# adaLN modulation GEMV: from column-wise accumulation plus ones-matmul to row-wise multiply-and-accumulate, with a re-laid-out weight array and re-used FFN buffers

A Trainium2 kernel in Tile, reviewed for correctness before it was run.

## The reference

~~~python
import math
import jax
import jax.numpy as jnp
from jax import lax
import numpy as np
D_MODEL = 2048
BATCH = 1
SEQ = 512
DEPTH = 1
CHUNK = 64
N_MIXERS = 2
N_RWKV = (DEPTH + N_MIXERS - 1) // N_MIXERS
N_MAMBA = DEPTH // N_MIXERS
RWKV_HEAD = 64
RWKV_HEADS = D_MODEL // RWKV_HEAD
LORA_DECAY = 96
LORA_ICLR = 96
LORA_VALUE = 64
LORA_GATE = 256
GN_EPS = 64e-5
SSM_INNER = 2 * D_MODEL
SSM_HEAD = 64
SSM_HEADS = SSM_INNER // SSM_HEAD
SSM_GROUPS = 8
SSM_HPG = SSM_HEADS // SSM_GROUPS
SSM_STATE = 128
SSM_CONV = 4
SSM_BC = SSM_GROUPS * SSM_STATE
SSM_CONV_DIM = SSM_INNER + 2 * SSM_BC
SSM_PROJ = SSM_INNER + SSM_CONV_DIM + SSM_HEADS
FFN_HIDDEN = 5504
FFN_CONV = 3
RMS_EPS = 1e-6
N_MOD = 6
kernel_name = "rwkv7_mamba2_convffn_sandwich_adaln_trunk"
def _rms(x, g):
    xf = x.astype(jnp.float32)
    y = xf * lax.rsqrt(jnp.mean(xf * xf, axis=-1, keepdims=True) + RMS_EPS)
    return (y * g).astype(x.dtype)
def _token_shift(x):
    return jnp.pad(x, ((0, 0), (1, 0), (0, 0)))[:, :-1]
def _causal_dwconv(x, w, b):
    width, ch = w.shape
    y = lax.conv_general_dilated(x, w[:, None, :], window_strides=(1,), padding=[(width - 1, 0)],
                                 dimension_numbers=("NWC", "WIO", "NWC"), feature_group_count=ch)
    return y + b
def _rwkv7_scan(r, decay, k, v, a_vec, b_vec):
    bsz, _, nh, hd = r.shape
    xs = tuple(jnp.moveaxis(t, 1, 0) for t in (r, decay, k, v, a_vec, b_vec))
    def step(state, inp):
        r_t, w_t, k_t, v_t, a_t, b_t = inp
        sa = jnp.einsum("bhvk,bhk->bhv", state, a_t)
        state = (state * w_t[:, :, None, :] + sa[..., None] * b_t[:, :, None, :]
                 + v_t[..., None] * k_t[:, :, None, :])
        return state, jnp.einsum("bhvk,bhk->bhv", state, r_t)
    s0 = jnp.zeros((bsz, nh, hd, hd), jnp.float32)
    _, y = lax.scan(step, s0, xs)
    return jnp.moveaxis(y, 0, 1)
def _rwkv7_mix(h, v_first, mu, w_rkv, w0, w1, w2, a0, a1, a2, v_lora, g1, g2,
               k_k, k_a, r_k, ln_w, ln_b, w_o):
    bsz, seq, d = h.shape
    xx = _token_shift(h) - h
    x_rkv = h[None] + xx[None] * mu[:3, None, None, :]
    r, k, v = jnp.einsum("nbtd,nde->nbte", x_rkv, w_rkv)
    xw = h + xx * mu[3]
    xa = h + xx * mu[4]
    xg = h + xx * mu[5]
    w = -jax.nn.softplus(-(w0 + jnp.tanh(xw @ w1) @ w2)) - 0.5
    decay = jnp.exp(-jnp.exp(w.astype(jnp.float32)))
    a = jax.nn.sigmoid(a0 + (xa @ a1) @ a2)
    g = jax.nn.sigmoid(xg @ g1) @ g2
    if v_first is None:
        v_first = v
    else:
        v0, v1, v2 = v_lora
        v = v + (v_first - v) * jax.nn.sigmoid(v0 + (x_rkv[2] @ v1) @ v2)
    heads = lambda t: t.astype(jnp.float32).reshape(bsz, seq, RWKV_HEADS, RWKV_HEAD)
    kk = heads(k * k_k)
    kk = kk * lax.rsqrt(jnp.maximum(jnp.sum(kk * kk, axis=-1, keepdims=True), 1e-24))
    k = k * (1 + (a - 1) * k_a)
    rh, kh, vh, ah = heads(r), heads(k), heads(v), heads(a)
    y = _rwkv7_scan(rh, heads(decay), kh, vh, -kk, kk * ah)
    mean = jnp.mean(y, axis=-1, keepdims=True)
    var = jnp.mean(jnp.square(y - mean), axis=-1, keepdims=True)
    y = (y - mean) * lax.rsqrt(var + GN_EPS)
    y = y * ln_w.reshape(RWKV_HEADS, RWKV_HEAD) + ln_b.reshape(RWKV_HEADS, RWKV_HEAD)
    y = y + jnp.sum(rh * kh * r_k, axis=-1, keepdims=True) * vh
    y = y.reshape(bsz, seq, d).astype(h.dtype) * g
    return y @ w_o, v_first
def _ssd_scan(xdt, adt, bm, cm):
    bsz, seq = xdt.shape[:2]
    nc = seq // CHUNK
    def chunks(t):
        return jnp.moveaxis(t.reshape(bsz, nc, CHUNK, *t.shape[2:]), 1, 0)
    mask = jnp.tril(jnp.ones((CHUNK, CHUNK), bool))[None, :, :, None, None]
    def step(state, inp):
        x_c, a_c, b_c, c_c = inp
        acs = jnp.cumsum(a_c, axis=1)
        seg = acs[:, :, None] - acs[:, None, :]
        lmat = jnp.exp(jnp.where(mask, seg, -jnp.inf))
        cb = jnp.einsum("blgn,bsgn->blsg", c_c, b_c)
        y = jnp.einsum("blsg,blsgr,bsgrp->blgrp", cb, lmat, x_c)
        y = y + jnp.einsum("blgn,bgrpn->blgrp", c_c, state) * jnp.exp(acs)[..., None]
        w_end = jnp.exp(acs[:, -1:] - acs)
        state = (state * jnp.exp(acs[:, -1])[..., None, None]
                 + jnp.einsum("blgn,blgr,blgrp->bgrpn", b_c, w_end, x_c))
        return state, y
    s0 = jnp.zeros((bsz, SSM_GROUPS, SSM_HPG, SSM_HEAD, SSM_STATE), jnp.float32)
    _, y = lax.scan(step, s0, (chunks(xdt), chunks(adt), chunks(bm), chunks(cm)))
    return jnp.moveaxis(y, 0, 1).reshape(bsz, seq, SSM_GROUPS, SSM_HPG, SSM_HEAD)
def _mamba2_mix(h, w_in, conv_w, conv_b, dt_bias, a_log, d_skip, norm_w, w_out):
    bsz, seq, _ = h.shape
    zxbcdt = h @ w_in
    z = zxbcdt[..., :SSM_INNER]
    xbc = zxbcdt[..., SSM_INNER:SSM_INNER + SSM_CONV_DIM]
    dt = zxbcdt[..., SSM_INNER + SSM_CONV_DIM:]
    xbc = jax.nn.silu(_causal_dwconv(xbc, conv_w, conv_b)).astype(jnp.float32)
    xs = xbc[..., :SSM_INNER].reshape(bsz, seq, SSM_GROUPS, SSM_HPG, SSM_HEAD)
    bm = xbc[..., SSM_INNER:SSM_INNER + SSM_BC].reshape(bsz, seq, SSM_GROUPS, SSM_STATE)
    cm = xbc[..., SSM_INNER + SSM_BC:].reshape(bsz, seq, SSM_GROUPS, SSM_STATE)
    dt = jax.nn.softplus(dt.astype(jnp.float32) + dt_bias).reshape(bsz, seq, SSM_GROUPS, SSM_HPG)
    a = -jnp.exp(a_log.astype(jnp.float32)).reshape(SSM_GROUPS, SSM_HPG)
    y = _ssd_scan(xs * dt[..., None], a * dt, bm, cm)
    y = y + xs * d_skip.reshape(SSM_GROUPS, SSM_HPG, 1)
    y = y.reshape(bsz, seq, SSM_INNER) * jax.nn.silu(z.astype(jnp.float32))
    y = _rms(y, norm_w).astype(h.dtype)
    return y @ w_out
def _conv_ffn(h, w_in, conv_w, conv_b, w_out):
    u = _causal_dwconv(h @ w_in, conv_w, conv_b)
    gate, val = jnp.split(u, 2, axis=-1)
    return (jax.nn.silu(gate) * val) @ w_out
def setup_inputs(seed: int = 0) -> dict:
    key = jax.random.key(seed)
    ks = iter(jax.random.split(key, 64))
    nrm = lambda shape, scale: scale * jax.random.normal(next(ks), shape, jnp.float32)
    uni = lambda shape, lo, hi: jax.random.uniform(next(ks), shape, jnp.float32, lo, hi)
    d = D_MODEL
    sd = d ** -0.5
    nv = max(N_RWKV - 1, 0)
    dt0 = jnp.exp(uni((N_MAMBA, SSM_HEADS), math.log(1e-3), math.log(1e-1)))
    return {
        "x": nrm((BATCH, SEQ, d), 1.0),
        "c": nrm((BATCH, d), 1.0),
        "ada_w": nrm((d, N_MOD * d), 0.5 * sd),
        "ada_b": nrm((N_MOD * d,), 0.02),
        "ada_table": nrm((DEPTH, N_MOD * d), 0.1),
        "norm_mix_pre": 1.0 + nrm((DEPTH, d), 0.1),
        "norm_mix_post": 1.0 + nrm((DEPTH, d), 0.1),
        "norm_ffn_pre": 1.0 + nrm((DEPTH, d), 0.1),
        "norm_ffn_post": 1.0 + nrm((DEPTH, d), 0.1),
        "rwkv_mu": uni((N_RWKV, 6, d), 0.0, 1.0),
        "rwkv_w_rkv": nrm((N_RWKV, 3, d, d), sd),
        "rwkv_w0": uni((N_RWKV, d), -6.0, -1.0),
        "rwkv_w1": nrm((N_RWKV, d, LORA_DECAY), sd),
        "rwkv_w2": nrm((N_RWKV, LORA_DECAY, d), 0.5 * LORA_DECAY ** -0.5),
        "rwkv_a0": nrm((N_RWKV, d), 0.1),
        "rwkv_a1": nrm((N_RWKV, d, LORA_ICLR), sd),
        "rwkv_a2": nrm((N_RWKV, LORA_ICLR, d), 0.5 * LORA_ICLR ** -0.5),
        "rwkv_v0": 1.0 + nrm((nv, d), 0.1),
        "rwkv_v1": nrm((nv, d, LORA_VALUE), sd),
        "rwkv_v2": nrm((nv, LORA_VALUE, d), 0.5 * LORA_VALUE ** -0.5),
        "rwkv_g1": nrm((N_RWKV, d, LORA_GATE), sd),
        "rwkv_g2": nrm((N_RWKV, LORA_GATE, d), LORA_GATE ** -0.5),
        "rwkv_k_k": 0.85 + nrm((N_RWKV, d), 0.05),
        "rwkv_k_a": 1.0 + nrm((N_RWKV, d), 0.05),
        "rwkv_r_k": nrm((N_RWKV, RWKV_HEADS, RWKV_HEAD), 0.1),
        "rwkv_ln_w": 1.0 + nrm((N_RWKV, d), 0.1),
        "rwkv_ln_b": nrm((N_RWKV, d), 0.01),
        "rwkv_w_o": nrm((N_RWKV, d, d), sd),
        "ssm_w_in": nrm((N_MAMBA, d, SSM_PROJ), sd),
        "ssm_conv_w": nrm((N_MAMBA, SSM_CONV, SSM_CONV_DIM), SSM_CONV ** -0.5),
        "ssm_conv_b": nrm((N_MAMBA, SSM_CONV_DIM), 0.01),
        "ssm_dt_bias": dt0 + jnp.log(-jnp.expm1(-dt0)),
        "ssm_a_log": jnp.log(uni((N_MAMBA, SSM_HEADS), 1.0, 16.0)),
        "ssm_d": 1.0 + nrm((N_MAMBA, SSM_HEADS), 0.1),
        "ssm_norm": 1.0 + nrm((N_MAMBA, SSM_INNER), 0.1),
        "ssm_w_out": nrm((N_MAMBA, SSM_INNER, d), SSM_INNER ** -0.5),
        "ffn_w_in": nrm((DEPTH, d, 2 * FFN_HIDDEN), sd),
        "ffn_conv_w": nrm((DEPTH, FFN_CONV, 2 * FFN_HIDDEN), FFN_CONV ** -0.5),
        "ffn_conv_b": nrm((DEPTH, 2 * FFN_HIDDEN), 0.01),
        "ffn_w_out": nrm((DEPTH, FFN_HIDDEN, d), FFN_HIDDEN ** -0.5),
    }
def reference(x, c, ada_w, ada_b, ada_table, norm_mix_pre, norm_mix_post, norm_ffn_pre,
              norm_ffn_post, rwkv_mu, rwkv_w_rkv, rwkv_w0, rwkv_w1, rwkv_w2, rwkv_a0, rwkv_a1,
              rwkv_a2, rwkv_v0, rwkv_v1, rwkv_v2, rwkv_g1, rwkv_g2, rwkv_k_k, rwkv_k_a, rwkv_r_k,
              rwkv_ln_w, rwkv_ln_b, rwkv_w_o, ssm_w_in, ssm_conv_w, ssm_conv_b, ssm_dt_bias,
              ssm_a_log, ssm_d, ssm_norm, ssm_w_out, ffn_w_in, ffn_conv_w, ffn_conv_b, ffn_w_out):
    mod = jax.nn.silu(c) @ ada_w + ada_b
    v_first = None
    for layer in range(DEPTH):
        sh_m, sc_m, g_m, sh_f, sc_f, g_f = jnp.split((mod + ada_table[layer])[:, None, :], N_MOD, axis=-1)
        h = _rms(x, norm_mix_pre[layer]) * (1 + sc_m) + sh_m
        idx = layer // N_MIXERS
        if layer % N_MIXERS == 0:
            v_lora = None if idx == 0 else (rwkv_v0[idx - 1], rwkv_v1[idx - 1], rwkv_v2[idx - 1])
            y, v_first = _rwkv7_mix(h, v_first, rwkv_mu[idx], rwkv_w_rkv[idx], rwkv_w0[idx],
                                    rwkv_w1[idx], rwkv_w2[idx], rwkv_a0[idx], rwkv_a1[idx],
                                    rwkv_a2[idx], v_lora, rwkv_g1[idx], rwkv_g2[idx],
                                    rwkv_k_k[idx], rwkv_k_a[idx], rwkv_r_k[idx],
                                    rwkv_ln_w[idx], rwkv_ln_b[idx], rwkv_w_o[idx])
        else:
            y = _mamba2_mix(h, ssm_w_in[idx], ssm_conv_w[idx], ssm_conv_b[idx], ssm_dt_bias[idx],
                            ssm_a_log[idx], ssm_d[idx], ssm_norm[idx], ssm_w_out[idx])
        x = x + g_m * _rms(y, norm_mix_post[layer])
        h = _rms(x, norm_ffn_pre[layer]) * (1 + sc_f) + sh_f
        f = _conv_ffn(h, ffn_w_in[layer], ffn_conv_w[layer], ffn_conv_b[layer], ffn_w_out[layer])
        x = x + g_f * _rms(f, norm_ffn_post[layer])
    return x
_drawn_inputs = setup_inputs
def setup_inputs(seed=0):
    import zlib
    import numpy as np
    out = dict(_drawn_inputs(seed))
    spreads = {}
    factors = {'rwkv_w1': 4.448, 'rwkv_w2': 4.392, 'rwkv_a0': 4.04, 'rwkv_ln_b': 8.0, 'ffn_conv_b': 8.0}
    for name, (base, spread) in spreads.items():
        noise = np.random.default_rng([zlib.crc32(name.encode()), seed]).standard_normal(out[name].shape)
        drawn = base * np.exp(spread * noise) if base else spread * noise
        out[name] = jnp.asarray(drawn.astype(out[name].dtype))
    for name, factor in factors.items():
        out[name] = (out[name] * factor).astype(out[name].dtype)
    return out
~~~

## The kernel before

This version passed the check below.

Parts that the change does not touch are left out, as marked.

~~~python
from contextlib import ExitStack, nullcontext
import numpy as np
import concourse.bacc as bacc
import concourse.bass as bass
import concourse.tile as tile
from concourse import mybir
from concourse.bass_utils import run_bass_kernel_spmd
F32 = mybir.dt.float32
F32R = mybir.dt.float32r
AF = mybir.ActivationFunctionType
ALU = mybir.AluOpType
T = 512
P = 128
HD = 64
NC = T // HD
CH = 8
NL, NF = 6, 3
NP = 1
HS = (slice(0, T // 2), slice(T // 2, T))
ALL = slice(0, T)
KAPPA = float(np.exp(-0.5))
RMS_EPS = 1e-6
GN_EPS = 64e-5
VEC_D = ["b0", "b1", "b2", "b3", "b4", "b5", "t0", "t1", "t2", "t3", "t4", "t5", "npre", "npost", "fpre", "fpost",
         "mu0", "mu1", "mu2", "mu3", "mu4", "mu5", "w0", "a0", "kk", "ka", "rk", "lnw", "lnb", "c"]
VI = {n: i for i, n in enumerate(VEC_D)}
class Cfg:
    def __init__(self, D, F, LW, LA, LG):
        self.D, self.F, self.LW, self.LA, self.LG = D, F, LW, LA, LG
        self.KT = D // P
        self.FT = F // P
        self.GT = LG // P
        u, mid = plan(self)
        self.mid = len(u) // CH
        self.units = u + mid + [None] * 0
        self.fo = self.mid + len(mid) // CH
        self.units += rows_out(self)
        self.nchunks = -(-len(self.units) // CH)
def out_passes(kt):
    sizes = []
    while kt:
        sizes.append(min(kt, 6 if kt > 4 else 4))
        kt -= sizes[-1]
    return sizes
# ... lines 45 to 48 left out
def out_order(ft, n):
    fs = out_rows(ft)
    e = ft - min(ft, 3)
    return [(f, i) for f in fs[:e] for i in range(n)] + [(f, i) for i in range(n) for f in fs[e:]]
def plan(g):
    KT, FT, GT = g.KT, g.FT, g.GT
    u = []
    nv0 = min(3, KT - 2) if KT > 2 else 0
    for kt in range(KT):
        u += [("w1", kt, 0), ("a1", kt, 0)] + [("g1", kt, j) for j in range(GT)]
# ... lines 59 to 82 left out
    for j in range(NF, NF + NP):
        u += [("fi", kt, q * FT + j) for q in (0, 1) for kt in range(KT)]
    u += [None] * (-len(u) % CH)
    mid = [("fi", kt, q * FT + j) for j in range(NF + NP, FT) for q in (0, 1) for kt in range(KT)]
    return u, mid
# ... lines 88 to 94 left out
def consts():
    i = np.arange(P)
    col = {}
    parts = []
    def add(name, a):
        col[name] = (sum(p.shape[1] for p in parts), a.shape[1])
        parts.append(a.astype(np.float32))
    h, m = i // HD, i % HD
    j = np.arange(HD)
# ... lines 104 to 119 left out
CONST, CCOL = consts()
def body(ctx, tc, g, ap):
    nc = tc.nc
    KT, FT, GT, D = g.KT, g.FT, g.GT, g.D
    V, S, G, PE = nc.vector, nc.scalar, nc.gpsimd, nc.tensor
    PSUM, DRAM = bass.MemoryType.PSUM, bass.MemoryType.DRAM
    cp = ctx.enter_context(tc.tile_pool(name="cp", bufs=1))
    wp = ctx.enter_context(tc.tile_pool(name="wp", bufs=1))
    pp = ctx.enter_context(tc.tile_pool(name="pp", bufs=1, space=PSUM))
    dp = ctx.enter_context(tc.tile_pool(name="dp", bufs=1, space=DRAM))
    def bank(i, shape=(P, T)):
        return pp.tile(list(shape), F32, tag=f"b{i}", name=f"bk{i}")
    def dram(name, shape):
        return dp.tile(list(shape), F32, tag=name, name=name)
    vec = cp.tile([P, len(VEC_D), KT], F32, name="vec")
    S.dma_start(vec, ap["vec"])
    fvec = cp.tile([P, 4, 2 * FT], F32, name="fvec")
    S.dma_start(fvec, ap["fvec"])
    ones = cp.tile([P, P], F32, name="ones")
# ... lines 139 to 141 left out
    eps_r = cp.tile([P, 1], F32, name="eps_r")
    V.memset(eps_r, RMS_EPS)
    eps_g = cp.tile([P, 1], F32, name="eps_g")
    V.memset(eps_g, GN_EPS)
    bt = cp.tile([P, 6, KT], F32, name="bt")
    V.tensor_tensor(bt, vec[:, 0:6, :], vec[:, 6:12, :], ALU.add)
    oka = cp.tile([P, KT], F32, name="oka")
    V.tensor_scalar(oka, vec[:, VI["ka"], :], -1.0, 1.0, ALU.mult, ALU.add)
    csig = cp.tile([P, KT], F32, name="csig")
    csi = S.activation(csig, vec[:, VI["c"], :], AF.Sigmoid)
    cs = cp.tile([P, KT], F32, name="cs")
    V.tensor_tensor(cs, csig, vec[:, VI["c"], :], ALU.mult)
    shm = cp.tile([P, KT], F32, name="shm")
    sm = cp.tile([P, KT], F32, name="sm")
    mods = {q: cp.tile([P, KT], F32, name=f"mod{q}") for q in (2, 3, 4, 5)}
    wst = {"load": 0, "split": 0, "use": 0, "raw": {}, "half": {}, "pool": 0, "end": g.mid}
    def w_load():
# ... lines 159 to 161 left out
        r = wp.tile([P, CH * P], F32, tag="wr", name="wr", bufs=3)
# ... lines 163 to 165 left out
    def w_split():
# ... lines 167 to 172 left out
        hi = wp.tile([P, n], F32R, tag="wh", name="wh", bufs=4)
        lo = wp.tile([P, n], F32R, tag="wl", name="wl", bufs=4)
# ... lines 175 to 203 left out
    def drain(*gens):
        while any(s in sides for s in gens):
            tick()
    def behind(on=True):
        return tc.issue_after(wst["last"].ins) if on else nullcontext()
    def mm3(out, key, x, start, stop, m=P, kp=P, cs=ALL):
# ... lines 210 to 215 left out
    def split(pool, src, tag, bufs, parts=P):
        hi = pool.tile([P, T], F32R, tag=tag + "h", name=tag + "h", bufs=bufs)
        lo = pool.tile([P, T], F32R, tag=tag + "l", name=tag + "l", bufs=bufs)
# ... lines 219 to 221 left out
    def rstd(pool, acc, b, name):
        ps = bank(b)
        PE.matmul(ps, ones, acc, start=True, stop=True)
        r = pool.tile([P, T], F32, tag=name, name=name)
# ... lines 226 to 235 left out
    XB = KT + 1
    xp = ctx.enter_context(tc.tile_pool(name="xp", bufs=1))
    early = ExitStack()
    kp_ = early.enter_context(tc.tile_pool(name="kcp", bufs=1))
    split_at = CCOL["m1"][0]
    cst = [kp_.tile([P, split_at], F32, name="cst"), None]
# ... lines 242 to 245 left out
    lp = early.enter_context(tc.tile_pool(name="lp", bufs=1))
# ... lines 247 to 255 left out
    hp = hp_stack.enter_context(tc.tile_pool(name="hp", bufs=1))
    exps(csi)
    h_t = [hp.tile([P, T + 1], F32, tag=f"h{k}", name=f"h{k}") for k in range(KT)]
    s1 = ExitStack()
    sp = s1.enter_context(tc.tile_pool(name="sp", bufs=1))
    crep = sp.tile([P, KT, 32], F32, name="crep")
    V.tensor_copy(crep, cs.unsqueeze(2).to_broadcast([P, KT, 32]))
    ada_q = {}
    def ada_load(kt):
        if kt < KT:
            hs = []
            hk = -(-KT // 2)
            for q in range(0, KT, hk):
                t = sp.tile([P, hk, 2 * P], F32, tag="ada", name="ada", bufs=3)
# ... lines 270 to 273 left out
    acc = sp.tile([P, T], F32, name="acc")
# ... lines 275 to 278 left out
    for kt in range(KT):
# ... lines 280 to 282 left out
        else:
            sq = sp.tile([P, T], F32, tag="xn", name="sq", bufs=3)
# ... lines 285 to 287 left out
    def gemv(kt):
# ... lines 289 to 295 left out
        ev = sp.tile([P, 2 * P], F32, tag="ev", name="ev", bufs=2)
        n = min(4, KT) * 32
        S.copy(ev[0:n], ps[0:n, 0:2 * P])
        ada_q[("ev", kt)] = (ev, n)
    def gsel(kt):
        if kt >= KT:
            return
        ev, n = ada_q.pop(("ev", kt))
        ps = bank(7)
        for q in range(2):
            PE.matmul(ps[:, q:q + 1], ev[0:n, q * P:(q + 1) * P], K("sel")[0:n], start=True, stop=True)
        V.tensor_tensor(shm[:, kt:kt + 1], ps[:, 0:1], bt[:, 0, kt:kt + 1], ALU.add)
        V.tensor_tensor(sm[:, kt:kt + 1], ps[:, 1:2], bt[:, 1, kt:kt + 1], ALU.add)
        V.tensor_scalar(sm[:, kt:kt + 1], sm[:, kt:kt + 1], 1.0, vc("npre", kt), ALU.add, ALU.mult)
    def hslot():
        return (xp.tile([P, T], F32R, tag="xh", name="xh", bufs=XB), xp.tile([P, T], F32R, tag="xl", name="xl", bufs=XB))
    def split_to(hl, src):
        S.copy(hl[0], src)
        V.tensor_tensor(hl[1], src, hl[0].bitcast(F32), ALU.subtract)
        return hl
    nv0 = min(3, KT - 2) if KT > 2 else 0
    lbank = [bank(0), bank(1)] + [bank(2 + j) for j in range(GT)]
    vbank = [bank(4 + j) for j in range(nv0)]
    xv = [None] * KT
    xxs = {}
    def pre(kt):
# ... lines 322 to 324 left out
        xn = sp.tile([P, T], F32, tag="xn", name="xn", bufs=3)
# ... lines 326 to 328 left out
        xxs[kt] = sp.tile([P, T], F32, tag="xx", name="xx", bufs=2)
# ... lines 330 to 335 left out
    for kt in range(KT):
        ada_load(kt + 2)
        h, xx = h_t[kt], xxs.pop(kt)
        pre(kt + 1)
        def mixed(m):
            t = sp.tile([P, T], F32, tag="xm", name="xm", bufs=4)
# ... lines 342 to 356 left out
    for src, n, fn, dst in [(lbank[0], g.LW, AF.Tanh, d_th), (lbank[1], g.LA, AF.Copy, d_al)] + [
            (lbank[2 + j], P, AF.Sigmoid, d_sg[j]) for j in range(GT)]:
        t = sp.tile([P, T], F32, tag="xm", name="lr", bufs=4)
        S.activation(t[0:n], src[0:n], fn)
        G.dma_start(dst[0:n], t[0:n])
    s1.close()
    wst["pool"] = 0
    QC = min(512, D)
    QB = QC // P
    def all_of(*vis):
        return [(vi, q) for vi in vis for q in range(D // QC)]
    def ada_jobs(pool, parts, bk, pace, bufs, eng=V, sums=1, get=None, last=False, to="ja"):
        todo = [(vi, q, k) for vi, q in parts for k in range(KT)]
        got = {}
        done = []
        def load(i):
            if i < len(todo):
                vi, q, k = todo[i]
                got[i] = get(i % bufs) if get else pool.tile([P, QC], F32, tag="js", name="js", bufs=bufs)
                nc.sync.dma_start(got[i], ap["ada2"][vi - 2, q, :, k])
        def finish():
            vi, q, a = done.pop()
            ps = bank(bk)
            for b in range(QB):
                PE.matmul(ps[:, b:b + 1], a[:, b * P:(b + 1) * P], ones[:, 0:1], start=True, stop=True)
                yield
            V.tensor_tensor(mods[vi][:, q * QB:(q + 1) * QB], ps[:, 0:QB], bt[:, vi, q * QB:(q + 1) * QB], ALU.add)
        for i in range(bufs):
            load(i)
        yield
        for n, (vi, q, k) in enumerate(todo):
            if k == 0:
                a = pool.tile([P, QC], F32, tag=to, name="ja", bufs=sums)
            w, c = got.pop(n), cs[:, k:k + 1]
            with behind(last):
                if k == 0:
                    eng.tensor_scalar(a, w, c, None, ALU.mult)
                elif eng is G:
                    G.tensor_tensor(w, w, c.to_broadcast([P, QC]), ALU.mult)
                    G.tensor_tensor(a, a, w, ALU.add)
                else:
                    eng.scalar_tensor_tensor(a, w, c, a, ALU.mult, ALU.add)
            if eng is not G:
                load(n + bufs)
            if k >= KT // 2 and done:
                yield from finish()
            for _ in range(pace[n % len(pace)]):
                yield
            if eng is G:
                load(n + bufs)
            if k == KT - 1:
                done.append((vi, q, a))
        for _ in range(6):
            yield
        yield from finish()
    vp_stack = ExitStack()
    vp = vp_stack.enter_context(tc.tile_pool(name="vp", bufs=1))
    def v_out(ps, b):
        vs = vp.tile([P, T], F32, tag="vs", name="vs", bufs=2)
        S.copy(vs, ps)
        G.dma_start(d_v[b], vs)
        yield
        tp = bank(2 + b % 2)
        for q in range(T // P):
            PE.matmul(tp[:, q * P:(q + 1) * P], vs[:, q * P:(q + 1) * P], K("cen"), start=True, stop=True)
        vt = vp.tile([P, T // P, P], F32, tag="vt", name="vt", bufs=2)
        V.tensor_copy(vt, tp.rearrange("p (q c) -> p q c", c=P))
        G.dma_start(d_vt[b].rearrange("(q p) c -> p q c", p=P), vt)
        yield
    def x_rest():
        for kt in range(KT):
            h = h_t[kt]
            xx = vp.tile([P, T], F32, tag="xx", name="xx", bufs=2)
            V.tensor_tensor(xx, h[:, 0:T], h[:, 1:T + 1], ALU.subtract)
            for m, d in ((1, d_xk), (0, d_xr)):
                t = vp.tile([P, T], F32, tag=f"xm{m}", name="xm", bufs=2)
                V.scalar_tensor_tensor(t, xx, vc(f"mu{m}", kt), h[:, 1:T + 1], ALU.mult, ALU.add)
                G.dma_start(d[kt], t)
                yield
    xrest = x_rest()
    sides.append(xrest)
    jobs = ada_jobs(vp, all_of(4), 7, (1, 1, 1, 2), 2)
    vouts = [v_out(vbank[j], j) for j in range(nv0)]
    for o in vouts:
        next(o)
    sides += vouts
    def kinner(name, b, x, ps, cs=ALL):
        for kt in range(KT):
            mm3(ps, (name, kt, b), x[kt], kt == 0, kt == KT - 1, cs=cs)
        return ps
    for b in range(nv0, KT - 2):
        ps = kinner("v", b, xv, bank(b % 2))
        o = v_out(ps, b)
        next(o)
        sides.append(o)
        if xrest not in sides and jobs is not None:
            sides.append(jobs)
            xk_jobs, jobs = jobs, None
    drain(xrest)
    def fetch(dst, kt):
        t = lp.tile([P, T], F32, tag="rl", name="rl", bufs=3)
        nc.sync.dma_start(t, dst[kt])
        return t
    def next_x(dst, x, kt):
        x[kt] = split_to(hslot(), fetch(dst, kt))
    def kouter(name, blocks, banks, x, after=None):
        ps = [bank(b) for b in banks]
        for kt in range(KT):
            for i, b in enumerate(blocks):
                mm3(ps[i], (name, kt, b), x[kt], kt == 0, kt == KT - 1)
            if after:
                after(kt)
        return ps
    xk = [None] * KT
    pv = kouter("v", (KT - 2, KT - 1), (0, 1), xv, lambda kt: next_x(d_xk, xk, kt))
    vl = [v_out(pv[i], KT - 2 + i) for i in range(2)]
    for o in vl:
# ... lines 474 to 480 left out
    lop = early.enter_context(tc.tile_pool(name="lop", bufs=1))
    ip = early.enter_context(tc.tile_pool(name="ip", bufs=1))
    sc = early.enter_context(tc.tile_pool(name="sc", bufs=1))
    ss_stack = ExitStack()
    pool_of = [ss_stack.enter_context(tc.tile_pool(name="scn1", bufs=1))]
    def c2(tag, bufs=1, shape=(P, NC, HD)):
        return pool_of[0].tile(list(shape), F32, tag=tag, name=tag, bufs=bufs)
    cst[1] = c2("cst2", 1, (P, CCOL["bo"][0] - split_at))
    nc.sync.dma_start(cst[1], ap["cst"][:, split_at:CCOL["bo"][0]])
    BND = [c2(f"bnd{i}", 1, (P, NC, 3, HD)) for i in range(2)]
    AB = c2("Ab", 1, (P, NC, P))
    V.memset(AB, 0.0)
    for t in BND:
        V.tensor_copy(t[:, :, 1], K("id64").unsqueeze(1).to_broadcast([P, NC, HD]))
    def lasting(tag, shape):
        return sc.tile(list(shape), F32, tag=tag, name=tag)
    TT, BH = lasting("tt", (P, NC, P)), lasting("bh", (P, NC, P))
    RI = lasting("ri", (P, 2, NC, HD))
    LH = [lasting(f"lh{i}", (P, NC, P)) for i in range(2)]
    RH = [lasting(f"rh{i}", (P, 2, NC, HD)) for i in range(2)]
    def fixed_parts():
        V.memset(TT, 0.0)
        yield
        V.memset(BH, 0.0)
        for i, hv in enumerate(HV):
            idb = K("id64")[hv].unsqueeze(1).to_broadcast([HD, NC, HD])
            yield
            V.tensor_copy(LH[i][hv, :, i * HD:i * HD + HD], idb)
# ... lines 509 to 512 left out
    ones_r = sc.tile([P, P], F32R, name="ones_r")
    bo = lp.tile([P, T], F32, tag="rl", name="bo", bufs=3)
# ... lines 515 to 518 left out
    def lora_load(name, d, n):
        t = lp.tile([P, T], F32, tag="rl", name="rl", bufs=3)
# ... lines 521 to 528 left out
    BP = 4 if KT % 4 == 0 else 2
    NB = KT // BP
    BLK = BP * 32
    d_tn = [dram(f"d_tn{i}", (BP, 2, 2, NC, 32, 32)) for i in range(NB)]
    d_tt = [dram(f"d_tt{i}", (BP, 2, 2, NC, 32, 32)) for i in range(NB)]
    HV = (slice(0, HD), slice(HD, P))
# ... lines 535 to 537 left out
    def stage1(p, kps, zps):
# ... lines 539 to 553 left out
        E = c2("v", 2, (P, NC, HD + 1))
# ... lines 555 to 594 left out
    def inverse(n):
        A = ip.tile([P, 32, 32], F32, tag="ia", name="ia")
        X = ip.tile([P, 32, 32], F32, tag="ix", name="ix")
        t = ip.tile([P, 32 * 8 + 16], F32, tag="it", name="it")
# ... lines 599 to 625 left out
    def load_a(p):
        n, q = p // BP, p % BP
        rhs, ab, tn = (sc.tile([P, NC, n], F32, tag=t, name=t) for t, n in (("rhs", P), ("ab", 32), ("tn", 32)))
# ... lines 629 to 638 left out
    def load_b(p):
        for i, hv in enumerate(HV):
            nc.sync.dma_start(BH[hv, :, HD - i * HD:P - i * HD], d_bnd[p][hv, :, 2 * i])
        E = sc.tile([P, NC, HD], F32, tag="E", name="E")
# ... lines 643 to 656 left out
    def parts(x):
        return split_to([pool_of[0].tile([P, T], F32R, tag=t, name=t) for t in ("hi", "lo")], flat(x))
# ... lines 659 to 773 left out
    def norm(p, yp, bv):
# ... lines 775 to 789 left out
        y = c2("y")
        V.tensor_tensor(flat(y), flat(cen), flat(zgs.pop(p)), ALU.mult)
        if roomy:
            yx[p] = split_to(hslot(), flat(y))
# ... lines 794 to 796 left out
    def lora2(p):
# ... lines 798 to 800 left out
        return zw, za
    sides.append(fixed)
    inv = [inverse(n) for n in range(NB)]
    begun = set()
    def invert_ready(done):
        for n in range(NB):
            if n not in begun and done >= (n + 1) * BP:
                begun.add(n)
                sides.append(inv[n])
    s1_of = None
    kb = (0, 1, 7)
    for b in range(KT - 2):
# ... lines 813 to 821 left out
        next(s1_of)
        sides.append(s1_of)
    if s1_of is not None:
        drain(s1_of)
    z = lora2(KT - 2)
    xr = [None] * KT
    pk = kouter("k", (KT - 2, KT - 1), (kb[(KT - 2) % 3], kb[(KT - 1) % 3]), xk, lambda kt: next_x(d_xr, xr, kt))
    s1_of = stage1(KT - 2, pk[0], z)
    next(s1_of)
    z = lora2(KT - 1)
    def last_two():
        yield from s1_of
        yield from stage1(KT - 1, pk[1], z)
    s1_last = last_two()
    sides.append(s1_last)
    fast.append(s1_last)
    for j in range(GT):
        lora_load("g" + str(j), d_sg[j], P)
    zgs = {}
    yx = [None] * KT
    def gate(p):
        while len(normed) < p - 1:
            tick()
        zg = bank(2)
        for j in range(GT):
            mm3(zg, ("g2", j, p), lor["g" + str(j)], j == 0, j == GT - 1)
        zgs[p] = c2("zg", 2)
        S.copy(flat(zgs[p]), zg)
    ld_a, ld_b, ld_k = {}, {}, {}
    roomy = []
    queue, normed, bonused, taken, grammed = [], set(), set(), set(), set()
    svs, at, ready = [None, None], [0], {}
    s2_a, s2_b = transfer(), chain()
    opened, jobs = [], []
    on_pool = len(all_of(2, 3)) * 5 // 8
    def begin():
        while fixed in sides or inv[0] in sides:
            yield
        ld_a[0], ld_b[0] = load_a(0), load_b(0)
        for i, hv in enumerate(HV):
            nc.sync.dma_start(LH[i][hv, :, HD - i * HD:P - i * HD], d_bnd[0][hv, :, 2 - 2 * i])
        while s1_last in sides:
            yield
        invert_ready(KT)
        ss_stack.close()
        pool_of[0] = ss_stack.enter_context(tc.tile_pool(name="scn2", bufs=1))
        opened.append(True)
        wst["pool"] = 2
        ld_k[0] = load_k(0)
        yield from solve(0)
        load_v(0, 0)
        load_v(0, 1)
        jobs.append(ada_jobs(pool_of[0], all_of(2, 3)[:on_pool], 2, (4,), 2, G, 2))
        sides.extend((s2_a, s2_b, jobs[0]))
    sides.append(begin())
    for b in range(KT):
        ps = bank((kb[KT % 3], kb[(KT - 2) % 3])[b] if b < 2 else 0)
        for kt in range(KT):
            mm3(ps, ("r", kt, b), xr[kt], kt == 0, kt == KT - 1)
            if b == KT - 1 and kt in normed and kt < KT - 4:
                next_x(d_y, yx, kt)
        if b:
            while not opened:
                tick()
            gate(b - 1)
        drain(inv[min(b + 1, KT - 1) // BP])
        while len(taken) < b - 1:
            tick()
        rsb = sc.tile([P, NC, HD], F32, tag="rsb", name="rsb", bufs=2)
        S.copy(flat(rsb), ps)
        queue.append(rsb)
    w0, n0 = first_out(KT)
    po = [None] * n0
    roomy.append(True)
    early_y = {}
    def take_y(kt):
        while kt not in normed:
            tick()
        if yx[kt] is None:
            yx[kt] = split_to(hslot(), early_y.pop(kt) if kt in early_y else fetch(d_y, kt))
    for b in range(n0):
        if b == 1:
# ... lines 904 to 907 left out
        if b == 1:
            while len(grammed) < KT:
                tick()
            gate(KT - 1)
# ... lines 912 to 925 left out
    drain(s2_a, s2_b)
    drain(jobs[0])
    ss_stack.close()
    early.close()
    ffn = ExitStack()
    tp = ffn.enter_context(tc.tile_pool(name="tp", bufs=1))
    ap_ = ffn.enter_context(tc.tile_pool(name="actp", bufs=1))
    d_act = [dram(f"d_act{j}", (P, T)) for j in range(FT)]
    HK = KT // 2
    TW = T // 2
    def spare(tag, name, w=T):
        return ap_.tile([P, w], F32, tag=tag, name=name)
    big = [ap_.tile([P, KT // 4, T], F32, tag=f"y{i}", name="yo") for i in range(4)]
    def pair(tag, name):
        t = ap_.tile([P, 2, T], F32, tag=tag, name=name)
        return [t[:, 0], t[:, 1]]
    gm, sf = (cp.tile([P, KT], F32, name=n) for n in ("gm", "sf"))
    gf = None
    V.tensor_scalar(sf, mods[4], 1.0, None, ALU.add)
    V.tensor_tensor(sf, sf, vec[:, VI["fpre"], :], ALU.mult)
    yo = [big[b // (KT // 4)][:, b % (KT // 4)] for b in range(KT)]
    acc1, accx = pair("b0", "acc")
    xts = pair("b2", "xt") + pair("b3", "xt") + pair("b5", "xt")
    NX = len(xts)
    sqs = pair("b4", "osq")
    def block_out(b, ps, acc, dst, sq, cs=ALL, scale=1.0):
        S.activation(dst[:, cs], ps[:, cs], AF.Copy, scale=scale)
        if b == 0:
            S.activation(acc[:, cs], ps[:, cs], AF.Square)
        else:
            S.activation(sq[:, cs], ps[:, cs], AF.Square)
            V.tensor_tensor(acc[:, cs], acc[:, cs], sq[:, cs], ALU.add)
    def rstd_to(r, accs, b, cs):
        ps = bank(b)
        for i, acc in enumerate(accs):
            PE.matmul(ps[:, cs], ones, acc[:, cs], start=i == 0, stop=i == len(accs) - 1)
        S.activation(r[:, cs], ps[:, cs], AF.Ln, bias=eps_r, scale=1.0 / D)
        S.activation(r[:, cs], r[:, cs], AF.Exp, scale=-0.5)
    h2 = [None] * KT
    made, used = [0, 0], [0]
    def between(h):
# ... lines 967 to 970 left out
        for kt in range(KT):
            y = yo[kt][:, cs]
            with behind():
                V.scalar_tensor_tensor(y, y, gm[:, kt:kt + 1], rs2[:, cs], ALU.mult, ALU.mult)
            V.tensor_tensor(y, y, xin[(h, kt // HK)][:, kt % HK], ALU.add)
            nc.sync.dma_start(d_x1[kt][:, cs], y)
            acc, on = ((accx, G), (acc1, V))[kt % 2]
            if kt < 2:
# ... lines 979 to 988 left out
        for kt in range(KT):
            while h == 0 and used[0] < kt:
                yield
            t, u = ap_.tile([P, TW], F32, tag="ht", name="ht", bufs=2), yo[kt][:, cs]
            G.tensor_tensor(t, u, rs3[:, cs], ALU.mult)
            S.activation(u, t, AF.Identity, bias=mods[3][:, kt:kt + 1], scale=sf[:, kt:kt + 1])
            if h == 0:
                h2[kt] = hslot()
# ... lines 997 to 1001 left out
    def fetch_x(h, q):
        t = xin[(h, q)] = tp.tile([P, HK, TW], F32, tag=f"t{h + 1}{'hl'[q]}", name="xin")
        nc.sync.dma_start(t, ap["xT"][q * HK:(q + 1) * HK, :, HS[h]].rearrange("k p c -> p k c"))
    for b in range(KT - NL):
        if b >= KT - NL - 4:
            fetch_x(*divmod(b - (KT - NL - 4), 2))
        ps = po[b] if b < n0 else kinner("wo", b, yx, bank((2, 6)[b % 2]))
        block_out(b, ps, acc1, yo[b], sqs[b % 2])
        if b == 1:
            jobs = ada_jobs(ap_, all_of(2, 3)[on_pool:], 7, (2,), NX, get=lambda i: xts[i], last=True, to="b1")
            sides.append(jobs)
    halves = [between(0), between(1)]
    drain(jobs)
    rs2, rs3 = pair("b1", "rs")
    V.tensor_tensor(gm, mods[2], vec[:, VI["npost"], :], ALU.mult)
    for h in range(2):
        for i in range(NL):
            b = KT - NL + i
            ps = bank((0, 1, 2, 3, 4, 5, 0, 1)[(NL * h + i) % 8])
# ... lines 1021 to 1024 left out
            block_out(b, ps, acc1, yo[b], sqs[b % 2], HS[h])
        sides.append(halves[h])
    act = [None] * FT
    units = {}
    def conv(ps, c, u):
        S.activation(u, ps, AF.Identity, bias=fvec[:, 3, c:c + 1], scale=fvec[:, 2, c:c + 1])
        V.scalar_tensor_tensor(u[:, 1:T], ps[:, 0:T - 1], fvec[:, 1, c:c + 1], u[:, 1:T], ALU.mult, ALU.add)
        V.scalar_tensor_tensor(u[:, 2:T], ps[:, 0:T - 2], fvec[:, 0, c:c + 1], u[:, 2:T], ALU.mult, ALU.add)
        return u
    def hidden(j, pg, pv):
        if not units:
            units["g"], units["v"] = pair("b2", "ug"), spare("b3", "uv")
        ug = conv(pg, j, units["g"][j % 2])
        silu = S.activation(ug, ug, AF.Silu)
        uv = conv(pv, FT + j, units["v"])
        kept = {FT - 3: "xh", FT - 2: "xl"}.get(j)
        if kept:
            act[j] = xp.tile([P, T], F32, tag=kept, name="act", bufs=XB)
            G.tensor_tensor(act[j], ug, uv, ALU.mult)
        else:
            G.tensor_tensor(ug, ug, uv, ALU.mult)
            G.dma_start(d_act[j], ug)
        return silu
    H0, H1 = HS
    tw = {n: [tp.tile([P, HK, TW], F32R, tag=f"{n}{q}", name=f"{n}{q}") for q in "hl"] for n in ("t1", "t2", "t3")}
    def tees():
# ... lines 1051 to 1055 left out
        for i in range(2):
            while made[1] < HK + (i + 1) * n:
                yield
            ya, yb = big[i], big[2 + i]
            with behind():
                V.tensor_tensor(ya[:, :, H0], ya[:, :, H0], ya[:, :, H1], ALU.subtract)
            yield
            parts_of("t1", i, ya[:, :, H0])
            for _ in range(3):
                yield
            with behind():
                V.tensor_tensor(ya[:, :, H1], ya[:, :, H1], yb[:, :, H1], ALU.subtract)
            yield
            parts_of("t3", i, ya[:, :, H1])
            for _ in range(3):
                yield
            with behind():
                V.tensor_tensor(yb[:, :, H1], yb[:, :, H1], ya[:, :, H0], ALU.add)
            yield
            parts_of("t2", i, yb[:, :, H1])
            for _ in range(3):
                yield
            with behind():
                V.tensor_tensor(yb[:, :, H0], yb[:, :, H0], yb[:, :, H1], ALU.subtract)
            yield
# ... lines 1081 to 1090 left out
    for h in range(2):
        if h:
            sides.append(sums)
        for kt in range(KT):
            while made[h] <= kt:
# ... lines 1096 to 1102 left out
    JS = list(range(NF + NP, FT))
    ss, s24, wx = {}, [], []
    l11, l12, l22 = {}, {}, {}
    def chunk(j, i):
        return ap["w"][g.mid + 4 * (j - JS[0]) + i]
    def f_raw(d, j, i):
        if j in JS:
            d[j] = (wp.tile([P, CH * P], F32, tag="wr", name="wr", bufs=3) if i else
                    ap_.tile([P, CH * P], F32, tag=f"b{j % 2}", name="w11"))
            nc.sync.dma_start(d[j], chunk(j, i))
    def f_sums(j):
        if j in JS:
            if j % 2 not in ss:
                ss[j % 2] = ap_.tile([P, 2, CH * P], F32, tag=f"y{j % 2}", name="ss")
# ... lines 1117 to 1120 left out
    def f_s2(j):
        if j in JS:
            if not s24:
                s24.append(ap_.tile([P, 2, CH * P], F32, tag="y2", name="s24"))
# ... lines 1125 to 1128 left out
    def f_split(n):
# ... lines 1130 to 1135 left out
        if n % 3 == 2:
            if not wx:
                wx.append(ap_.tile([P, 2, CH * P], F32R, tag="y3", name="wx"))
# ... lines 1139 to 1145 left out
        for o in range(2):
            hi = wp.tile([P, m], F32R, tag="wh", name="wh", bufs=4)
            lo = wp.tile([P, m], F32R, tag="wl", name="wl", bufs=4)
# ... lines 1149 to 1157 left out
    def product(n, ps, start, stop):
        for k, (wh, wl) in enumerate(ready_w.pop(n)):
            xh, xl = moving(n % 7, k)
            PE.matmul(ps, wh, xh, start=start and k == 0, stop=False, skip_group_check=True)
# ... lines 1162 to 1164 left out
    for j in range(NF, NF + NP):
        pq = []
        for q in range(2):
            ps = bank(order[nb % 7])
            nb += 1
            pq.append(kinner("fi", q * FT + j, h2, ps))
        hidden(j, *pq)
    drain(sums)
# ... lines 1173 to 1179 left out
    f_split(2)
    sides.append(tee4())
    late, tmp = None, []
    for m, j in enumerate(JS):
        n = 7 * m
        A, B, C = (bank(order[(nb + i) % 7])[:, 0:TW] for i in range(3))
        nb += 3
        if not tmp:
            t = ap_.tile([P, 3, TW], F32, tag="b4", name="p1")
            tmp.extend([[t[:, i] for i in range(3)], pair("b5", "cg")])
        (p1, u2, u3), (cg, cv) = tmp
        f_sums(j + 1)
# ... lines 1192 to 1215 left out
        f_raw(l22, j + 1, 3)
        if m == len(JS) - 1:
            wst.update(use=g.fo * CH, load=g.fo, split=2 * g.fo, end=g.nchunks)
            for _ in range(3):
                w_load()
            for _ in range(2):
                w_split()
        product(n + 6, C, False, True)
        V.tensor_tensor(cg[:, H1], C, u2, ALU.subtract)
        f_split(n + 9)
        def late(j=j, cg=cg, cv=cv):
            return hidden(j, cg, cv)
    exps(late())
    ffn.close()
    ap_ = ctx.enter_context(tc.tile_pool(name="outp", bufs=1))
    jobs = ada_jobs(ap_, all_of(5), 7, (2,), 3, last=True)
    sides.append(jobs)
    acc2 = ap_.tile([P, T], F32, name="acc2")
    rs4 = ap_.tile([P, T], F32, name="rs4")
    fo = [None] * KT
    def last(h, b):
        cs = HS[h]
        rstd_to(rs4, (acc2,), b, cs)
        for _ in range(10):
            yield
        xts, of, prev = [], [G if h and kt % 4 == 3 else V for kt in range(KT)], {}
        def behind_its(e):
            return tc.issue_after(prev[e].ins) if h and e in prev else nullcontext()
        def scaled(kt):
            if h:
                xts.append(ap_.tile([P, T], F32, tag=f"act{kt % FT}", name="x1t"))
            else:
                xts.append(ap_.tile([P, T], F32, tag="uv", name="x1t", bufs=2))
            nc.sync.dma_start(xts[kt][:, cs], d_x1[kt][:, cs])
            with behind_its(of[kt]):
                prev[of[kt]] = of[kt].tensor_tensor(fo[kt][:, cs], fo[kt][:, cs], rs4[:, cs], ALU.mult)
        def added(kt):
            with behind_its(of[kt]):
                prev[of[kt]] = of[kt].tensor_tensor(xts[kt][:, cs], fo[kt][:, cs], xts[kt][:, cs], ALU.add)
            nc.sync.dma_start(ap["out"][kt, :, cs], xts[kt][:, cs])
        for kt in range(KT + 1):
            if kt < KT:
# ... lines 1258 to 1268 left out
    steps = [(f, run[4]) for run in runs for f in rows]
    place = {f: i for i, f in enumerate(rows)}
    def fetch_act(i):
        if i < FT and act[rows[i]] is None:
            f = rows[i]
            act[f] = ap_.tile([P, T], F32, tag=f"act{f}", name="act")
            nc.sync.dma_start(act[f], d_act[f])
    for i in range(8):
        fetch_act(i)
    ahl = {}
    def ahead(k):
        for e in range(k, min(k + 4, len(steps))):
            if e not in ahl:
                f, cs = steps[e]
# ... lines 1283 to 1286 left out
    for r, (b0, n, h, end, cols) in enumerate(runs):
        pf = [bank((nb + i) % 8) for i in range(n)]
        nb += n
        for f, i in out_order(FT, n):
            k = place[f]
            fetch_act(k + 8)
            ahead(r * FT + k)
            mm3(pf[i], ("fo", f, b0 + i), ahl[r * FT + k], k == 0, k == FT - 1, cs=cols)
            if k == FT - 1:
                b = b0 + i
                if gf is None:
                    drain(jobs)
                    gf = cp.tile([P, KT], F32, name="gf")
                    V.tensor_tensor(gf, mods[5], vec[:, VI["fpost"], :], ALU.mult)
                if h == 0:
                    fo[b] = xp.tile([P, T], F32, tag="xh" if b % 2 else "xl", name="fo", bufs=XB)
                sq = ap_.tile([P, T], F32, tag="ug", name="osq", bufs=2)
                block_out(b, pf[i], acc2, fo[b], sq, cols, gf[:, b:b + 1])
        if end:
            tail = last(h, (nb + 4) % 8)
            if h:
                for _ in tail:
                    pass
            else:
                sides.append(tail)
    while sides:
        tick()
WMAP = [("w1", "rwkv_w1"), ("a1", "rwkv_a1"), ("g1", "rwkv_g1"), ("w2", "rwkv_w2"), ("a2", "rwkv_a2"), ("g2", "rwkv_g2"),
        ("wo", "rwkv_w_o"), ("fi", "ffn_w_in"), ("fo", "ffn_w_out")]
def layout(x):
    D, F = x["x"].shape[-1], x["ffn_w_out"].shape[1]
    g = Cfg(D, F, x["rwkv_w1"].shape[2], x["rwkv_a1"].shape[2], x["rwkv_g1"].shape[2])
    KT, FT = g.KT, g.FT
    w = {s: x[n][0] for s, n in WMAP}
    w["r"], w["k"], w["v"] = x["rwkv_w_rkv"][0]
    tiles = np.zeros((g.nchunks * CH, P, P), np.float32)
    for i, key in enumerate(g.units):
        if key is None:
            continue
        n, r, c = key
        t = w[n][r * P:(r + 1) * P, c * P:(c + 1) * P]
        tiles[i, :t.shape[0], :t.shape[1]] = t
    a = {"w": np.ascontiguousarray(tiles.reshape(g.nchunks, CH, P, P).transpose(0, 2, 1, 3).reshape(g.nchunks, P, CH * P))}
    ada = x["ada_w"].reshape(KT, P, 6, KT, P)
    a["ada1"] = np.ascontiguousarray(ada[:, :, 0:2].transpose(3, 1, 0, 2, 4).reshape(KT, P, KT, 2 * P))
    q = min(512, D)
    a["ada2"] = np.ascontiguousarray(
        x["ada_w"].reshape(KT, P, 6, D // q, q)[:, :, 2:].transpose(2, 3, 1, 0, 4))
    cols = list(x["ada_b"].reshape(6, D)) + list(x["ada_table"][0].reshape(6, D))
    cols += [x[n][0] for n in ("norm_mix_pre", "norm_mix_post", "norm_ffn_pre", "norm_ffn_post")]
    cols += list(x["rwkv_mu"][0])
    cols += [x[n][0].reshape(D) for n in ("rwkv_w0", "rwkv_a0", "rwkv_k_k", "rwkv_k_a", "rwkv_r_k", "rwkv_ln_w", "rwkv_ln_b")]
    cols += [x["c"][0]]
    a["vec"] = np.ascontiguousarray(np.stack(cols).reshape(len(VEC_D), KT, P).transpose(2, 0, 1))
    f = np.concatenate([x["ffn_conv_w"][0], x["ffn_conv_b"]], 0)
    a["fvec"] = np.ascontiguousarray(f.reshape(4, 2 * FT, P).transpose(2, 0, 1))
    a["xT"] = np.ascontiguousarray(x["x"][0].T.reshape(KT, P, T))
    a["cst"] = CONST
    return g, a
def kernel(**inputs):
    g, arrays = layout({n: np.asarray(v) for n, v in inputs.items()})
    nc = bacc.Bacc("TRN2", target_bir_lowering=False, num_devices=1)
    ap = {n: nc.dram_tensor(n, v.shape, mybir.dt.from_np(v.dtype), kind="ExternalInput").ap() for n, v in arrays.items()}
    ap["out"] = nc.dram_tensor("out", (g.KT, P, T), F32, kind="ExternalOutput").ap()
    with tile.TileContext(nc, schedule_with_timeline_sim=True) as tc:
        with ExitStack() as ctx:
            body(ctx, tc, g, ap)
    r = run_bass_kernel_spmd(nc, [arrays], core_ids=[0])
    out = r.results[0]["out"]
    return np.ascontiguousarray(out.reshape(g.D, T).T)[None]
~~~

## The change

The modulation vectors 3 (most of it), 4 and 5 were built on VectorE by scaling 512-wide weight columns, summing them over 16 k-tiles and reducing over partitions with small matmuls. The change stores those weights transposed in `ada3`. Each block of 128 outputs then needs one multiply by a broadcast row of silu(c) with an accumulated sum, and no PSUM bank or matmul. The row goes once through DRAM (`d_c`) and is broadcast to all partitions in three phases, in halves where space is short. The blocks that GpSimd computes keep the old path with a smaller `ada2`.

~~~diff
--- before.py
+++ after.py
@@ -23,8 +23,13 @@
 GN_EPS = 64e-5
 VEC_D = ["b0", "b1", "b2", "b3", "b4", "b5", "t0", "t1", "t2", "t3", "t4", "t5", "npre", "npost", "fpre", "fpost",
          "mu0", "mu1", "mu2", "mu3", "mu4", "mu5", "w0", "a0", "kk", "ka", "rk", "lnw", "lnb", "c"]
 VI = {n: i for i, n in enumerate(VEC_D)}
+def on_pool(d):
+    return d // min(512, d) * 2 * 5 // 8
+def row_blocks(d):
+    n = min(512, d) // P
+    return [(vi, b) for vi in range(2, 6) for b in range(d // P) if ((vi - 2) * (d // P) + b) // n >= on_pool(d)]
 class Cfg:
     def __init__(self, D, F, LW, LA, LG):
         self.D, self.F, self.LW, self.LA, self.LG = D, F, LW, LA, LG
         self.KT = D // P
@@ -362,8 +367,9 @@
     s1.close()
     wst["pool"] = 0
     QC = min(512, D)
     QB = QC // P
+    ROWS = row_blocks(D)
     def all_of(*vis):
         return [(vi, q) for vi in vis for q in range(D // QC)]
     def ada_jobs(pool, parts, bk, pace, bufs, eng=V, sums=1, get=None, last=False, to="ja"):
         todo = [(vi, q, k) for vi, q in parts for k in range(KT)]
@@ -372,9 +378,9 @@
         def load(i):
             if i < len(todo):
                 vi, q, k = todo[i]
                 got[i] = get(i % bufs) if get else pool.tile([P, QC], F32, tag="js", name="js", bufs=bufs)
-                nc.sync.dma_start(got[i], ap["ada2"][vi - 2, q, :, k])
+                nc.sync.dma_start(got[i], ap["ada2"][(vi - 2) * (D // QC) + q, :, k])
         def finish():
             vi, q, a = done.pop()
             ps = bank(bk)
             for b in range(QB):
@@ -408,8 +414,31 @@
                 done.append((vi, q, a))
         for _ in range(6):
             yield
         yield from finish()
+    d_c = dram("d_c", (KT, P))
+    part = cp.tile([P, KT], F32, name="part")
+    def c_row(t, cols=slice(0, D)):
+        n = cols.stop - cols.start
+        nc.sync.dma_start(t, d_c.rearrange("k p -> (k p)")[cols].unsqueeze(0).to_broadcast([P, n]))
+        return t
+    def row_jobs(todo, crow, get, bufs, pace, cols=slice(0, D)):
+        got = {}
+        def load(i):
+            if i < len(todo):
+                got[i] = get(i % bufs)
+                nc.sync.dma_start(got[i], ap["ada3"][ROWS.index(todo[i])][:, cols])
+        for i in range(bufs):
+            load(i)
+        yield
+        for n, (vi, b) in enumerate(todo):
+            w, to = got.pop(n), part[:, b:b + 1]
+            with behind():
+                V.scalar_tensor_tensor(w, w, 1.0, crow, ALU.mult, ALU.mult, accum_out=to)
+            V.tensor_tensor(mods[vi][:, b:b + 1], to, mods[vi][:, b:b + 1] if cols.start else bt[:, vi, b:b + 1], ALU.add)
+            load(n + bufs)
+            for _ in range(pace):
+                yield
     vp_stack = ExitStack()
     vp = vp_stack.enter_context(tc.tile_pool(name="vp", bufs=1))
     def v_out(ps, b):
         vs = vp.tile([P, T], F32, tag="vs", name="vs", bufs=2)
@@ -434,9 +463,11 @@
                 G.dma_start(d[kt], t)
                 yield
     xrest = x_rest()
     sides.append(xrest)
-    jobs = ada_jobs(vp, all_of(4), 7, (1, 1, 1, 2), 2)
+    nc.sync.dma_start(d_c.rearrange("k p -> p k"), cs)
+    crow = c_row(vp.tile([P, D], F32, name="crow"))
+    jobs = row_jobs([r for r in ROWS if r[0] == 4], crow, lambda i: vp.tile([P, D], F32, tag="js", name="js", bufs=2), 2, 9)
     vouts = [v_out(vbank[j], j) for j in range(nv0)]
     for o in vouts:
         next(o)
     sides += vouts
@@ -852,9 +883,8 @@
     queue, normed, bonused, taken, grammed = [], set(), set(), set(), set()
     svs, at, ready = [None, None], [0], {}
     s2_a, s2_b = transfer(), chain()
     opened, jobs = [], []
-    on_pool = len(all_of(2, 3)) * 5 // 8
     def begin():
         while fixed in sides or inv[0] in sides:
             yield
         ld_a[0], ld_b[0] = load_a(0), load_b(0)
@@ -870,9 +900,9 @@
         ld_k[0] = load_k(0)
         yield from solve(0)
         load_v(0, 0)
         load_v(0, 1)
-        jobs.append(ada_jobs(pool_of[0], all_of(2, 3)[:on_pool], 2, (4,), 2, G, 2))
+        jobs.append(ada_jobs(pool_of[0], [(g // (D // QC) + 2, g % (D // QC)) for g in range(on_pool(D))], 2, (4,), 2, G, 2))
         sides.extend((s2_a, s2_b, jobs[0]))
     sides.append(begin())
     for b in range(KT):
         ps = bank((kb[KT % 3], kb[(KT - 2) % 3])[b] if b < 2 else 0)
@@ -944,10 +974,8 @@
     V.tensor_scalar(sf, mods[4], 1.0, None, ALU.add)
     V.tensor_tensor(sf, sf, vec[:, VI["fpre"], :], ALU.mult)
     yo = [big[b // (KT // 4)][:, b % (KT // 4)] for b in range(KT)]
     acc1, accx = pair("b0", "acc")
-    xts = pair("b2", "xt") + pair("b3", "xt") + pair("b5", "xt")
-    NX = len(xts)
     sqs = pair("b4", "osq")
     def block_out(b, ps, acc, dst, sq, cs=ALL, scale=1.0):
         S.activation(dst[:, cs], ps[:, cs], AF.Copy, scale=scale)
         if b == 0:
@@ -1007,9 +1035,10 @@
             fetch_x(*divmod(b - (KT - NL - 4), 2))
         ps = po[b] if b < n0 else kinner("wo", b, yx, bank((2, 6)[b % 2]))
         block_out(b, ps, acc1, yo[b], sqs[b % 2])
         if b == 1:
-            jobs = ada_jobs(ap_, all_of(2, 3)[on_pool:], 7, (2,), NX, get=lambda i: xts[i], last=True, to="b1")
+            jobs = row_jobs([r for r in ROWS if r[0] < 4], c_row(spare("b2", "crow", D)),
+                            lambda i: tp.tile([P, D], F32, tag=f"t3{'hl'[i]}", name="js"), 2, 8)
             sides.append(jobs)
     halves = [between(0), between(1)]
     drain(jobs)
     rs2, rs3 = pair("b1", "rs")
@@ -1032,9 +1061,10 @@
         V.scalar_tensor_tensor(u[:, 2:T], ps[:, 0:T - 2], fvec[:, 0, c:c + 1], u[:, 2:T], ALU.mult, ALU.add)
         return u
     def hidden(j, pg, pv):
         if not units:
-            units["g"], units["v"] = pair("b2", "ug"), spare("b3", "uv")
+            t = ap_.tile([P, 4, T], F32, tag="b2", name="ug")
+            units["g"], units["v"] = [t[:, 0], t[:, 1]], t[:, 2]
         ug = conv(pg, j, units["g"][j % 2])
         silu = S.activation(ug, ug, AF.Silu)
         uv = conv(pv, FT + j, units["v"])
         kept = {FT - 3: "xh", FT - 2: "xl"}.get(j)
@@ -1227,9 +1257,14 @@
             return hidden(j, cg, cv)
     exps(late())
     ffn.close()
     ap_ = ctx.enter_context(tc.tile_pool(name="outp", bufs=1))
-    jobs = ada_jobs(ap_, all_of(5), 7, (2,), 3, last=True)
+    def in_halves():
+        for cols in (slice(0, D // 2), slice(D // 2, D)):
+            row = c_row(ap_.tile([P, D // 2], F32, tag="crow", name="crow"), cols)
+            yield from row_jobs([r for r in ROWS if r[0] == 5], row,
+                                lambda i: ap_.tile([P, D // 2], F32, tag="js", name="js", bufs=2), 2, 5, cols)
+    jobs = in_halves()
     sides.append(jobs)
     acc2 = ap_.tile([P, T], F32, name="acc2")
     rs4 = ap_.tile([P, T], F32, name="rs4")
     fo = [None] * KT
@@ -1330,9 +1365,10 @@
     ada = x["ada_w"].reshape(KT, P, 6, KT, P)
     a["ada1"] = np.ascontiguousarray(ada[:, :, 0:2].transpose(3, 1, 0, 2, 4).reshape(KT, P, KT, 2 * P))
     q = min(512, D)
     a["ada2"] = np.ascontiguousarray(
-        x["ada_w"].reshape(KT, P, 6, D // q, q)[:, :, 2:].transpose(2, 3, 1, 0, 4))
+        x["ada_w"].reshape(KT, P, 6, D // q, q)[:, :, 2:].transpose(2, 3, 1, 0, 4).reshape(-1, P, KT, q)[:on_pool(D)])
+    a["ada3"] = np.ascontiguousarray(np.stack([x["ada_w"][:, vi * D + b * P:vi * D + (b + 1) * P].T for vi, b in row_blocks(D)]))
     cols = list(x["ada_b"].reshape(6, D)) + list(x["ada_table"][0].reshape(6, D))
     cols += [x[n][0] for n in ("norm_mix_pre", "norm_mix_post", "norm_ffn_pre", "norm_ffn_post")]
     cols += list(x["rwkv_mu"][0])
     cols += [x[n][0].reshape(D) for n in ("rwkv_w0", "rwkv_a0", "rwkv_k_k", "rwkv_k_a", "rwkv_r_k", "rwkv_ln_w", "rwkv_ln_b")]
~~~

## The check

The check is the build for the chip, then a run in the instruction-level simulator with its race detector on. The run must end, and the outputs must be finite and agree with the reference within bounds. The ways it can end:

A. it passes
B. a data race: two accesses to the same memory (SBUF, PSUM or DRAM) that nothing orders, a PSUM bank conflict among them
C. a semaphore race: a wait that different increments can meet, or an increment or clear that is not ordered with a wait and can change what the wait sees
D. deadlock or hang: instructions wait on each other for ever, whether the build finds the cycle, the simulator stops, or the run times out
E. NaN or inf turns up in an output or on the way
F. wrong values: finite, but they differ from the reference by more than the check allows
G. a read of memory that was never written or still holds another tile's data, or an access out of bounds
H. the build refuses the kernel: no space, an operand or instruction that the hardware rules do not allow, or a check of the builder such as low-precision accumulation
I. the chip stops the program with an error

## The review, before the run

**Coverage of the modulation columns.** `on_pool(2048)` is 4·2·5//8 = 5. The GpSimd list is therefore (2,0..3) and (3,0), which fills all of `mods[2]` and columns 0–3 of `mods[3]`. `row_blocks` keeps blocks with `((vi-2)*16+b)//4 >= 5`: 12 for vi=3 (b = 4..15), 16 for vi=4 and 16 for vi=5. Nothing is missed or done twice. `ada2` now has five leading entries, and `(vi - 2) * (D // QC) + q` reaches at most 4.

**Layout.** `ada3` row (vi,b) is `ada_w[:, block].T`, which is [128 outputs, 2048 inputs]. `cs[p,k]` is input k·128+p. It is stored as `d_c[k,p]` and read back flat as `(k p)`, so `crow[j]` matches column j. The half-column form adds onto `bt` for `cols.start == 0` and onto `mods` for 1024. That is correct.

**d_c.** It is a tracked DRAM tile, written once and read four times. The write-to-read order is derived from the accesses, as for `d_v` and `d_act`. The store through `rearrange("k p -> p k")` has a non-contiguous last dimension, so it makes 2048 four-byte runs. The Trainium skill's page "DMA: Bandwidth & Descriptors" treats that as a cost of one descriptor per element, not as an error. The count is far below the 65,535-per-engine limit. A builder check against such a pattern is the remaining risk.

**Row loads.** `load(n + bufs)` comes after the multiply that reads tile n. The new tile of a tag thus waits on the old tile's last reader. With `bufs=2` and `get(i % bufs)`, the tags `t3h` and `t3l` alternate. Each is 2048·4 = 8 KiB, the size of the `tw` tiles. `tw["t3"]` is first written after `drain(jobs)`. `fetch_x` uses only `t1*` and `t2*`.

**b2 and b3.** `crow` (8 KiB) takes `b2`, and `drain(jobs)` precedes the first `hidden`, which takes `b2` for [P,4,T]. `b3` loses both visible users, so 4+4 KiB becomes 8+0. Slice 3 of `ug` is never read, and `conv` writes all of `u` before any other use.

**Space per partition.**
- Constants come to about 5088 B with `part`, `wp` to 28672 B if a split half is 512 columns wide, and `xp` to 69632 B.
- In the FFN phase `tp` is 49152 B and `actp` 32768+24576+2048 = 59392 B, giving 211936 B in all. That is 64 B more than before.
- In the last phase, 41 `act` tags take 83968 B. `acc2` and `rs4` take 4096, `ug` and `uv` 8192, and `crow` plus two `js` 12288. That makes 108544 B and the same total of 211936 B.
- The limit is about 208 KiB by the Trainium skill's "SBUF — State Buffer" page. This fits with about 1 KiB spare.
- `vp` grows from 26 to 44 KiB. It replaces `sp`, whose visible tiles alone are 48 KiB.

**Ordering and deadlock.** `behind()` ties the multiply to an already issued weight split. That split does not depend on this product. The second `crow` of `in_halves` waits only on multiplies traced earlier. All `mods` columns are complete before use: `sf` after the early job, `between` after `drain(jobs)`, `gf` after its own drain. The vp-phase drain is in lines not shown, but the change leaves that structure alone.

**part.** A column is written by the accumulator output and read by the next VectorE add. Its reuse by another `vi` stays on the same engine with tracked dependencies. No PSUM bank is added; the row jobs free bank 7.

**Numerics.** A 2048-term fp32 sum replaces an fp32 sum of the same terms in another order.

**Least trusted.** This is `V.scalar_tensor_tensor(w, w, 1.0, crow, ALU.mult, ALU.mult, accum_out=to)`. It needs the accumulator to sum, not apply `op1`, and to overwrite `to`, because `part` is never cleared. The call has the shape of a deliberate dot product, but no shown line uses it earlier. The transposed `d_c` store comes second.

Chances: A 75%, B 2%, C 1%, D 4%, E 2%, F 4%, G 2%, H 9%, I 1%.

Forecast: A

## The result

The version passed the check. It also gave the right result on a Trainium2 chip.

## Which parts matter

Each of these was run through the same check:

- the change without its part at lines 438 to 856 (from `jobs = ada_jobs(vp, all_of(4), 7, (1, 1, 1, 2), 2)`) of the kernel before: was refused by the build ("IndexError: index 8 for dimension 0 is out of range [0, 5) for [5, 128, 16, 512]. Note bass does not support negative indexing. /   line 220, in mm3: tick() /   line 206, in tick: if next(s, "end") == "end":")

## Why

The version passed the check and gave the right result on a Trainium2 chip. That settles the points the review left open.

**Coverage and the smaller `ada2`.** `on_pool(2048)` is 5. GpSimd therefore keeps (2,0) to (2,3) and (3,0), and `row_blocks` takes the other 12 + 16 + 16 blocks. `ada2` is cut to five entries, so every caller with a later index has to move to `ada3`.

The run with one part left out decides this. The kept line `jobs = ada_jobs(vp, all_of(4), 7, (1, 1, 1, 2), 2)` asks for entry (4-2)·4+0 = 8. The build refused it with "index 8 for dimension 0 is out of range [0, 5) for [5, 128, 16, 512]". The layout and the callers had to change together.

**The accumulated sum.** `V.scalar_tensor_tensor(w, w, 1.0, crow, ALU.mult, ALU.mult, accum_out=to)` must sum, and must overwrite `to`. `part` is never cleared, and the simulator fills unwritten memory with NaN. Had the accumulator added onto the old content, the first use of each column would have taken in unwritten memory. Had it multiplied, the modulation would be wrong. The pass speaks against both.

**The two halves of vector 5.** The addend is `mods[vi][:, b:b+1] if cols.start else bt[:, vi, b:b+1]`. The first half starts from the bias and the second adds to the result. Using `bt` both times would overwrite the first half and give finite wrong values (not run).

**Row order.** The store through `rearrange("k p -> p k")` puts `cs[p,k]` at `d_c[k,p]`. The flat read `(k p)` then matches the column order of the transposed weights. A flat read in the other order would pair weights with the wrong inputs (not run). The build accepted the strided store.

**Buffer re-use.** In `row_jobs`, `load(n + bufs)` is traced after the multiply that reads tile n. Each new load thus comes after its slot's last reader in code order, and Tile derives the wait. The second `crow` of `in_halves` also follows every multiply of the first half, because `yield from` finishes that half first. In both cases the holder stands before the waiter, so no cycle forms.

Loads into `t3h` and `t3l`, and the multiplies that read them, are traced before `drain(jobs)` returns, and `tw["t3"]` is created later. `crow` in `b2` has its last reader traced before that drain returns, and `hidden` takes `b2` afterwards. Inside that tile, `ug` uses slices 0 and 1 and `uv` uses `t[:, 2]`. Giving `uv` slice 1 would let it overwrite the gate of every odd `j` (not run).

**Reads of the results.** `gm` reads `mods[2]`, which comes from the GpSimd job alone, and `drain(jobs[0])` ends that job before the FFN pools open. The use of `mods[3]` follows `drain(jobs)`, and `gf` follows its own drain. A read traced before its job has written the column would find unwritten memory or, for vector 5 between the halves, only the first half's sum (not run).

**Space.** The build found room. The review's total of 211936 B against about 208 KiB fits that, but the build printed no figure.

The evidence does not show how much numerical margin remains or whether the change is faster. It also does not show which other parts of the change are individually necessary.

## On a chip

A simulator pass alone leaves open whether the [P,1] accumulator output is visible to the next VectorE add. The Trainium skill's page "VectorE: DVE Perf Modes" says such a same-engine read without a semaphore can be stale on silicon; here Tile derives the wait, and the stated chip run gave the right result. Nothing shown gives its speed there or the number of runs.

## The review in hindsight

The forecast was right. The deciding steps were the block count ("12 for vi=3 (b = 4..15), 16 for vi=4 and 16 for vi=5"), the byte totals per phase, and placing each re-used tag before or after `drain(jobs)`. The run with a part left out bears on the first of these, since the old vector 4 caller fails at once on the five-entry `ada2`.

"Least trusted" named the accumulator call and rightly saw that overwriting matters "because `part` is never cleared". It could have gone one step further. With NaN in unwritten memory, an accumulator that adds to old content would show on the first column used, so that part of the doubt points to E or G; the review tied it to no ending.

The review checked the index bound only for the calls that remain. It did not say that every old `ada_jobs` caller past entry 4 had been replaced. The diff shows all three replaced: the vector 4 call, the rest of vectors 2 and 3, and the vector 5 call.

## What to carry to other kernels

When a change shrinks or re-lays out an input array, list every caller of the old index formula and compute its largest index against the new shape. The run with one old caller kept was refused for exactly that. When an accumulator output goes to a tile that nothing clears, check that it overwrites: one that adds would take in the old content, which is NaN in the simulator where memory was never written and an earlier sum where the column is used again.
